# Two-layer hybrid trunk with convolution, spatial gating, expert lookup and final normalisation

A Trainium2 kernel in raw Bass, and a series of changes to it. Each change is traced through the code, then its result is given.

The kernel carries 288 token columns in eight feature chunks of 128 partitions through two layers and a final normalisation. Sync streams weight blocks into four slots of `raw`; the scalar engine writes their upper part to `w_hi`, vector and gpsimd write the remainder to `w_lo`, and the tensor engine forms each product from three matmuls into PSUM. The semaphores `raw_in`, `hi`, `lo`, `mm` and `evac` pass each block from one engine to the next, and `x_up` counts the `add_experts` and `add_gated` updates of the residual `x`. At the end the tensor engine sums squares in bank 4, the scalar engine writes their root to `root`, and the vector engine inverts it in place. Vector then writes six chunks of `t_op`, scalar and gpsimd write the last two, and sync stores `y_out`.

## The inputs

The reference program's inputs, by name, type and shape:

~~~text
x_prompt: float32 [1, 256, 1024]
x_sample: float32 [8, 4, 1024]
state_conv: float32 [2, 8, 2, 1024]
p_prompt: float32 [2, 1, 256, 256]
p_sample: float32 [2, 8, 4, 256]
ln1: float32 [2, 1024]
w_in: float32 [2, 1024, 7168]
ln_v: float32 [2, 1024]
w_s: float32 [2, 8, 128, 128]
b_s: float32 [2, 8, 128]
conv_w: float32 [2, 3, 1024]
w_a: float32 [2, 1024, 1024]
w_b: float32 [2, 1024, 1024]
w_o: float32 [2, 1024, 1024]
ln2: float32 [2, 1024]
w_q: float32 [2, 1024, 2048]
k1: float32 [2, 128, 128]
k2: float32 [2, 128, 128]
u_tab: float32 [2, 16384, 1024]
v_tab: float32 [2, 16384, 1024]
ln3: float32 [2, 1024]
w_pg: float32 [2, 1024, 1024]
w_ple: float32 [2, 256, 1024]
ln_f: float32 [1024]
~~~

## The kernel

This version passes the check below. Parts that the changes do not touch are left out, as marked.

~~~python
import concourse.bass as bass
from concourse import mybir
from contextlib import ExitStack
P = 128
DEPTH = 2
D = 1024
C = D // P
SEQ, DEC_B, DEC_S = 256, 8, 4
DEC = DEC_B * DEC_S
T = SEQ + DEC
CHUNK = 128
GROUPS = 8
HEADS = 8
KEYS = 128
TOPK = 16
D_PLE = 256
CP = D_PLE // P
EPS = 1e-6
TILES = SEQ // P
PER_BLOCK = P // DEC
S_BLOCKS = HEADS // PER_BLOCK
BLOCKS = S_BLOCKS + TILES * HEADS
PAIRS = BLOCKS // 2
PICKS = S_BLOCKS * TOPK
RING = 3
N_EXPERTS = KEYS * KEYS
W_SCALE = 32768.0
W_TINY = 2.0 ** -24
EXT = 2 + SEQ + DEC_B * (2 + DEC_S)
SEGS = ["v", "u", "c", "x", "b", "ga", "gb"]
Q_A = 14
Q_B = 16
Q_O = 18
Q_Q = 20
Q_U = 24
Q_V = Q_U + KEYS // 4
Q_PLE = Q_V + KEYS // 4
Q_PG = Q_PLE + 1
QUADS = Q_PG + 2
UNITS = 4 * QUADS
U_MIX = 16
GROUP = 4
N_GROUPS = SEQ // GROUP
PER_QUAD = N_GROUPS // U_MIX
U_ONLY = 3
U_TOP = KEYS // 4 - U_ONLY - U_MIX
N_FINE = 4 * (U_TOP + U_ONLY)
LOWS = KEYS + 1
E_MIX = 4 * (U_TOP + U_ONLY)
EVACS = UNITS - KEYS - 2 * 4
NORMS = 4
SQUARES = 4 * C
V_BANK = [0, 1, 2, 3, 5, 6, 7, 4]
OUT_BANK = [4, 5, 6, 7, 2, 3, 4, 5]
PLE_BANK = [0, 0, 6, 2]
GATE_BANK = [0, 1, 2, 3, 5, 6, 7, 3]
PREPS = 8 * C + CP
T_OPS = 4 * C
HALF = KEYS // 8
X_UNITS = C * T // SEQ
X_UPS = 2 * C
# ... lines 62 to 65 left out
ALU = mybir.AluOpType
ACT = mybir.ActivationFunctionType
AX = mybir.AxisListType
LOWEST = -3.0e38
def hybrid_trunk(nc, stream, u_rows, x_in, pe_in, conv_in, gains_in, ws_in, ws_blk_in, bias_in, keys_in,
                 y_out, conv_out, v_out):
    ctx = ExitStack()
    with ctx:
        def sb(name, shape, dt, where=ctx):
            return where.enter_context(nc.sbuf_tensor(name, shape, dt))
        def sem(name):
            return ctx.enter_context(nc.semaphore(name))
# ... lines 78 to 149 left out
        ps = ctx.enter_context(nc.psum_tensor("ps", [P, 8, 512], F32))
# ... lines 151 to 153 left out
        def small(at, n):
            return ps[:, 6, at:at + n]
# ... lines 156 to 160 left out
        x_keep = nc.dram_tensor("x_keep", (P, C * T), F32, kind="Internal").ap()
# ... lines 162 to 191 left out
        op_lo = sem("op_lo")
        plus = sem("plus")
        scaled = sem("scaled")
        sig = sem("sig")
        tr_ok = sem("tr_ok")
        tok_ok = sem("tok_ok")
        s_ok = sem("s_ok")
        s_used = sem("s_used")
        s_sum = sem("s_sum")
        part_hi = sem("part_hi")
        sq_dve = sem("sq_dve")
        sq_last = sem("sq_last")
        inv_ok = sem("inv_ok")
        scaled_x = sem("scaled_x")
        t_pool = sem("t_pool")
        x_up = sem("x_up")
        cx_ok = sem("cx_ok")
        after_ok = sem("after_ok")
        tap_ok = [sem(f"tap_ok{k}") for k in range(3)]
        sc_ok = sem("sc_ok")
        sc_in = sem("sc_in")
        top_ok = sem("top_ok")
        ex_ok = sem("ex_ok")
        rt_w = sem("rt_w")
        rT_ok = sem("rT_ok")
        rT_in = sem("rT_in")
        hot_eq = sem("hot_eq")
# ... lines 219 to 244 left out
        def flat(ap):
            return ap.rearrange("p a b -> p (a b)")
        def sample(ap):
            return ap.rearrange("p c (b s) -> p c b s", b=DEC_B)
        def unit_ap(tensor, k):
            return tensor[:, bass.ds(k, 1), :].rearrange("p o n -> p (o n)")
        @block.sync
        def _(sp):
            quads = stream.rearrange("(q j) p n -> j q p n", j=4)
            sp.dma_start(gains[:, :, :, :], gains_in).then_inc(gains_got, 16)
            sp.dma_start(raw[:, 0, :], quads[0, 0]).then_inc(raw_in[0], 16)
            for c in range(0, C, 2):
                sp.dma_start(x[:, c:c + 2, :], x_in[:, c:c + 2, :]).then_inc(x_got[c // 2], 16)
            for j in range(1, 4):
                sp.dma_start(raw[:, j, :], quads[j, 0]).then_inc(raw_in[j], 16)
            with sp.Fori(1, DEPTH * QUADS) as q:
                free = [sp.snap(q * 4 + (j - 3)) for j in range(4)]
                for j in range(4):
                    src = quads[j][bass.ds(q, 1)].rearrange("o p n -> (o p) n")
                    sp.wait_ge(lo, free[j])
                    sp.dma_start(raw[:, j, :], src).then_inc(raw_in[j], 16)
            for c in range(0, C, 2):
                if c < C - 2:
                    sp.wait_ge(t_ok, DEPTH * T_OPS + c + 2)
                else:
                    sp.wait_ge(t_pool, 2)
                sp.dma_start(y_out[:, c:c + 2, :], t_op[:, c:c + 2, :]).then_inc(out_y, 16)
        @block.gpsimd
        def _(pool):
            v_rows = stream.rearrange("k p n -> (k p) n")
            pool.iota(iota[:, :], [[1, P]], base=0, channel_multiplier=0,
                      allow_small_or_imprecise_dtypes=True).then_inc(const_pool, 1)
            pool.wait_ge(const_dve, 3)
            pool.affine_select(ident[:, :], ident[:, :], [[-1, P]], ALU.is_equal, 0.0, base=0,
                               channel_multiplier=1).then_inc(const_pool, 1)
            def sum_chunks(n, direct=0):
                acc = sq[:, 0, :]
                for k in range(1, C - direct):
                    pool.wait_ge(sq_ok, n + k + 1)
                    a = pool.tensor_tensor(acc, acc, sq[:, k, :], ALU.add)
                    if k < C - direct - 1:
                        pool.drain()
                a.then_inc(sum_ok, 1)
            for L in range(DEPTH):
                sum_chunks(L * SQUARES)
                pool.wait_ge(x_up, L * X_UPS + C)
                pool.sem_inc(passed, 1)
                pool.memset(ws_blk[:, :, :], 0.0)
# ... lines 293 to 312 left out
                sum_chunks(L * SQUARES + C)
                pool.wait_ge(t_ok, L * T_OPS + 2 * C)
                pool.sem_inc(passed, 1)
                pool.dma_start(v_out[bass.ds(L, 1)].rearrange("o p c t -> (o p) c t"),
                               t_op[:, :, SEQ:T]).then_inc(out_v, 16)
                pool.wait_ge(conv_got, L * 32 + 32)
                pool.sem_inc(passed, 1)
# ... lines 320 to 342 left out
                pool.dma_start(x_keep, flat(x[:, :, :])).then_inc(kept, 16)
                pool.wait_ge(lo, L * UNITS + 4 * Q_U + 2)
                pool.sem_inc(passed, 1)
                pool.sem_inc(lo_half, 2)
                def lower(k, lo_col, hi_col):
                    return pool.tensor_tensor(w_lo[:, k % 2, lo_col:hi_col], raw[:, k, lo_col:hi_col],
                                              w_hi[:, k % 2, lo_col:hi_col].bitcast(F32), ALU.subtract)
                with pool.Fori(0, U_TOP + U_ONLY) as i:
                    for j in range(4):
                        pool.wait_ge(hi_half, L * N_FINE + i * 4 + (j + 1))
                        lower((j + 2) % 4, 0, D // 2).then_inc(lo_half, 1)
                        pool.wait_ge(hi, L * UNITS + i * 4 + (4 * Q_U + j + 3))
                        lower((j + 2) % 4, D // 2, D).then_inc(lo, 1)
                def gather(k):
                    table, at = (u_rows, 0) if k < PICKS else (v_rows, 1)
# ... lines 358 to 367 left out
                def lower_unit(q, j):
                    pool.wait_ge(hi, L * UNITS + q * 4 + (j + 3))
                    lower((j + 2) % 4, 0, D // 2).then_inc(lo_half, 1)
                    lower((j + 2) % 4, D // 2, D).then_inc(lo, 1)
                with pool.Fori(Q_V - U_MIX, Q_V - 1) as q:
                    for j in range(4):
# ... lines 374 to 376 left out
                pool.wait_ge(evac, L * EVACS + (4 + 4 * Q_V))
                pool.sem_inc(passed, 1)
                pool.dma_start(pe_op[:, :, :], pe_in[bass.ds(L, 1)].rearrange("o p c t -> (o p) c t")
                               ).then_inc(pe_got, 16)
                for k in range(RING - 1, 2 * PICKS):
                    gather(k)
                    if k == PICKS:
                        pool.wait_ge(m_lo, L * KEYS + X_UNITS)
                        pool.sem_inc(passed, 1)
                        pool.dma_start(flat(x[:, :, :]), x_keep).then_inc(back, 16)
                pool.drain()
                sum_chunks(L * SQUARES + 3 * C, direct=C // 2)
            pool.wait_ge(scaled_x, 2)
            pool.wait_ge(inv_ok, 1)
            for c in range(C - 2, C):
                pool.tensor_tensor(t_op[:, c, :], t_op[:, c, :], root[:, :], ALU.mult).then_inc(t_pool, 1)
            pool.wait_ge(out_v, 16 * DEPTH)
            pool.wait_ge(out_c, 16 * DEPTH)
            pool.wait_ge(kept, 16 * DEPTH)
            pool.wait_ge(out_y, 16 * C // 2)
        @block.scalar
        def _(act):
            for _ in range(4):
                act.nop().then_inc(evac, 1)
            act.wait_ge(const_dve, 3)
            def squares(c):
                act.activation(sq[:, c, :], x[:, c, :], ACT.Square).then_inc(sq_ok, 1)
            act.activation(spare[:, :], eps[:, :], ACT.Copy)
            act.wait_ge(raw_in[0], 16)
            act.activation(w_hi[:, 0, :], raw[:, 0, :], ACT.Copy).then_inc(hi, 1)
            act.wait_ge(gains_got, 16)
            for c in range(C):
                act.wait_ge(x_got[c // 2], 16)
                act.activation(h_hi[:, c, :], x[:, c, :], ACT.Copy, scale=gains[:, 0, 0, c:c + 1]).then_inc(op_hi, 1)
            act.wait_ge(raw_in[1], 16)
            act.activation(w_hi[:, 1, :], raw[:, 1, :], ACT.Copy).then_inc(hi, 1)
            for c in range(C):
                squares(c)
            for L in range(DEPTH):
                q0 = L * QUADS
                u0 = L * UNITS
                def split(q, j):
                    act.wait_ge(raw_in[j], (q0 + q) * 16 + 16)
                    act.activation(w_hi[:, j % 2, :], raw[:, j, :], ACT.Copy).then_inc(hi, 1)
                def split_ple(j):
                    act.wait_ge(raw_in[j], (q0 + Q_PLE) * 16 + 16)
                    act.activation(w_hi[:, j % 2, 0:D // 2], raw[:, j, 0:D // 2], ACT.Copy).then_inc(hi, 1)
                def segment(q_first, quads, evacuate):
                    with act.Fori(0, quads) as i:
                        for j in range(4):
                            act.wait_ge(mm, u0 + i * 4 + (4 * q_first + j + 1))
                            evacuate(i, j).then_inc(evac, 1)
                            split(i + (q_first + (j + 2) // 4), (j + 2) % 4)
                def fine_quad(i, beside=None, back_to=None):
                    for j in range(4):
                        k = (j + 2) % 4
                        act.wait_ge(mm_half, L * N_FINE + i * 4 + (j + 1))
                        act.wait_ge(raw_in[k], (q0 + i) * 16 + (16 * (Q_U + (j + 2) // 4) + 16))
                        act.activation(w_hi[:, k % 2, 0:D // 2], raw[:, k, 0:D // 2], ACT.Copy
                                       ).then_inc(hi_half, 1)
                        if j == 0 and back_to is not None:
                            bring_table(back_to)
                        act.wait_ge(mm, u0 + i * 4 + (4 * Q_U + j + 1))
                        act.activation(w_hi[:, k % 2, D // 2:D], raw[:, k, D // 2:D], ACT.Copy
                                       ).then_inc(hi, 1)
# ... lines 442 to 445 left out
                def fine_segment(first, quads, beside=None):
                    with act.Fori(first, first + quads) as i:
                        fine_quad(i, beside)
                def bring_table(func):
                    act.activation(spare[:, :], eps[:, :], func)
                def mean_root(n):
                    bring_table(ACT.Sqrt)
                    act.wait_ge(ss_ok, L * NORMS + n)
                    act.activation(root[:, :], ps[:, 4, 0:T], ACT.Sqrt, bias=eps[:, 0:1],
                                   scale=1.0 / D).then_inc(rt_ok, 1)
                def upper(dst, src, scale=1.0):
                    act.activation(dst, src, ACT.Copy, scale=scale).then_inc(op_hi, 1)
                def gain(kind, c):
                    return gains[:, :, :, :].rearrange("p l k c -> p (l k c)")[:, bass.ds(L * (8 * C) + kind * C + c, 1)]
                def emptied(n):
                    act.wait_ge(evac, L * EVACS + (n + 5))
                def to_z(first, func):
                    def evacuate(i, j):
                        return act.activation(unit_ap(z, i * 4 + (first + j)), ps[:, j, 0:T], func)
                    return evacuate
                def step(q, j):
                    act.wait_ge(mm, u0 + q * 4 + (j + 1))
                    split(q + (j + 2) // 4, (j + 2) % 4)
                def gelu(n):
                    emptied(n)
                    return act.activation(unit_ap(z, n), unit_ap(z, n), ACT.Gelu_apprx_tanh)
# ... lines 472 to 507 left out
                def mixed(c):
                    act.wait_ge(s_used, L * GROUPS + (c + 1))
                    upper(h_hi[:, c, :], z[:, 8 + c, :])
# ... lines 511 to 579 left out
                def one_tiles(e, n):
                    return act.activation(mat[:, bass.ds(e, n), :].rearrange("p o t -> p (o t)"),
                                          ones[:, 0:1].to_broadcast([P, n * SEQ]), ACT.Copy)
# ... lines 583 to 591 left out
                def low_halves(g, b, of):
                    act.wait_ge(hot_up, L * N_GROUPS + g + 1)
                    for t in of:
                        act.activation(hots[b][:, 2, t, :], hots[b][:, 0, t, :], ACT.Copy,
                                       scale=routeT[:, 3, bass.ds(g * GROUP + t, 1)]).then_inc(hot_low, 1)
                def mixing_gelu(j):
                    act.activation(ps[:, j, 0:SEQ], ps[:, j, 0:SEQ], ACT.Gelu_apprx_tanh).then_inc(au_ok, 1)
                def mat_upper(e, j):
                    act.activation(h_hi[:, j, 0:SEQ], unit_ap(mat, e), ACT.Copy).then_inc(m_hi, 1)
                def rest_of_ones(u, j):
                    if j == 2:
                        act.wait_ge(rT_in, L + 1)
                        low_halves(0, 0, range(GROUP))
                    one_tiles((u - (E_MIX - 4)) * below + E_MIX, below)
# ... lines 606 to 645 left out
                def unit_done(q, j):
                    act.wait_ge(mm, u0 + (q * 4 + j + 1))
                def keep_sum(tile, half):
                    act.activation(v_sum[:, tile, half * 512:half * 512 + 512], ps[:, 4 + 2 * tile + half, :], ACT.Copy,
                                   scale=1.0 / W_SCALE).then_inc(sum_act, 1)
                for j in range(2):
                    act.wait_ge(v_half, L * KEYS + (KEYS - 3 + j))
                    act.wait_ge(raw_in[j + 2], (q0 + Q_PLE) * 16)
                    act.activation(w_hi[:, j, 0:D // 2], raw[:, j + 2, 0:D // 2], ACT.Copy).then_inc(v_hi, 1)
                    if j == 0:
                        mat_upper(KEYS - 1, 3)
                    unit_done(Q_PLE - 1, j)
                    act.activation(w_hi[:, j, D // 2:D], raw[:, j + 2, D // 2:D], ACT.Copy).then_inc(hi, 1)
                unit_done(Q_PLE - 1, 2)
                split_ple(0)
# ... lines 661 to 667 left out
                def gained(c):
                    act.wait_ge(x_up, L * X_UPS + (C + c + 1))
                    upper(b_hi[:, c, :], x[:, c, :], gain(3, c))
                def keep_ple(j):
                    for k in range(2):
                        a = act.activation(z[:, 2 * j + k, :], ps[:, PLE_BANK[j] + k, 0:T], ACT.Copy)
                    a.then_inc(evac, 1)
                def gate_upper(j):
                    act.wait_ge(raw_in[j], (q0 + Q_PG) * 16 + 16)
                    act.activation(w_hi[:, j, D // 2:D], raw[:, j, D // 2:D], ACT.Copy).then_inc(part_hi, 1)
                def gate_rest(j):
                    unit_done(Q_PLE, j + 2)
                    act.activation(w_hi[:, j, 0:D // 2], raw[:, j, 0:D // 2], ACT.Copy).then_inc(hi, 1)
                unit_done(Q_PLE, 0)
                split_ple(2)
# ... lines 683 to 686 left out
                unit_done(Q_PLE, 1)
                split_ple(3)
                keep_ple(1)
                gained(4)
                gained(5)
                gate_rest(0)
                gained(6)
                gained(7)
                gate_upper(1)
                keep_ple(2)
                gate_rest(1)
                keep_ple(3)
                for c in range(C // 2 - 1):
                    squares(c)
                act.activation(sq[:, C // 2 - 1, :], x[:, C // 2 - 1, :], ACT.Square).then_inc(sq_ok, 1 + C // 2)
                def sigmoid(c):
                    act.wait_ge(scaled, L * C + (c + 1))
                    act.activation(ps[:, GATE_BANK[c], 0:T], ps[:, GATE_BANK[c], 0:T], ACT.Sigmoid).then_inc(sig, 1)
                def next_operand(c):
                    act.wait_ge(x_up, L * X_UPS + (2 * C + c + 1))
                    if L < DEPTH - 1:
                        upper(h_hi[:, c, :], x[:, c, :], gain(7, c))
                    squares(c)
                step(Q_PG, 0)
                step(Q_PG, 1)
                mean_root(4)
                step(Q_PG, 2)
# ... lines 714 to 722 left out
                next_operand(2)
                for c in range(5, C):
                    if c == 5 or L < DEPTH - 1:
                        step(Q_PG + 1, c - 4)
                    sigmoid(c)
                    next_operand(c - 2)
                next_operand(C - 2)
                if L < DEPTH - 1:
                    next_operand(C - 1)
            act.activation(spare[:, :], eps[:, :], ACT.Sqrt)
            act.wait_ge(ss_ok, DEPTH * NORMS + 1)
            act.activation(root[:, :], ps[:, 4, 0:T], ACT.Sqrt, bias=eps[:, 0:1], scale=1.0 / D).then_inc(rt_ok, 1)
            act.wait_ge(x_up, DEPTH * X_UPS + C)
            for c in range(C - 2, C):
                act.activation(t_op[:, c, :], x[:, c, :], ACT.Copy, scale=gains[:, DEPTH - 1, 7, c:c + 1]
                               ).then_inc(scaled_x, 1)
        @block.vector
        def _(dve):
            dve.memset(ones[:, :], 1.0).then_inc(const_dve, 1)
            dve.memset(ident[:, :], 1.0).then_inc(const_dve, 1)
            dve.memset(eps[:, :], EPS).then_inc(const_dve, 1)
            for _ in range(2):
                dve.nop().then_inc(g_used, 1)
            dve.wait_ge(gains_got, 16)
            dve.sem_inc(x_up, C)
            def first_lower(j):
                dve.wait_ge(hi, j + 1)
                dve.tensor_tensor(w_lo[:, j, :], raw[:, j, :], w_hi[:, j, :].bitcast(F32),
                                  ALU.subtract).then_inc(lo, 1)
            first_lower(0)
            for c in range(C):
# ... lines 754 to 767 left out
            for L in range(DEPTH):
                u0 = L * UNITS
                def split(q, j):
                    dve.wait_ge(hi, u0 + q * 4 + (j + 1))
                    dve.tensor_tensor(w_lo[:, j % 2, :], raw[:, j, :], w_hi[:, j % 2, :].bitcast(F32),
                                      ALU.subtract).then_inc(lo, 1)
                def ahead(q, j):
                    split(q + (j + 2) // 4, (j + 2) % 4)
                def segment(q_first, quads):
                    dve.sem_inc(passed, 1)
                    with dve.Fori(0, quads) as i:
                        for j in range(4):
                            ahead(i + q_first, j)
                def gain(kind, c):
                    return gains[:, :, :, :].rearrange("p l k c -> p (l k c)")[:, bass.ds(L * (8 * C) + kind * C + c, 1)]
                def evacuated(quads):
                    dve.wait_ge(evac, L * EVACS + (4 + 4 * quads))
                def inverse_root(n):
                    dve.wait_ge(rt_ok, L * NORMS + n)
                    dve.reciprocal(root[:, :], root[:, :])
                    dve.drain()
                def normalised(kind, c, src):
                    dve.scalar_tensor_tensor(out=unit_ap(t_op, c), in0=unit_ap(src, c), scalar=gain(kind, c),
                                             in1=root[:, :], op0=ALU.mult, op1=ALU.mult).then_inc(t_ok, 1)
                def lower(n, c, hi_of, lo_of, src):
                    dve.wait_ge(op_hi, L * PREPS + n + 1)
                    dve.tensor_tensor(unit_ap(lo_of, c), unit_ap(src, c), unit_ap(hi_of, c).bitcast(F32),
                                      ALU.subtract).then_inc(op_lo, 1)
                def lower_scaled(n, c, kind, hi_of, lo_of):
                    dve.wait_ge(op_hi, L * PREPS + n + 1)
                    dve.scalar_tensor_tensor(out=lo_of[:, c, :], in0=x[:, c, :], scalar=gain(kind, c),
                                             in1=hi_of[:, c, :].bitcast(F32), op0=ALU.mult, op1=ALU.subtract
                                             ).then_inc(op_lo, 1)
                def evacuate(q, j, dst, factor):
                    dve.wait_ge(mm, u0 + q * 4 + (j + 1))
                    dve.tensor_tensor(dst, ps[:, j, 0:T], factor, ALU.mult).then_inc(evac, 1)
                def first_v(n):
                    dve.wait_ge(mm, u0 + (n + 1))
                    dve.tensor_tensor(z[:, n, :], ps[:, V_BANK[n], 0:T], root[:, :], ALU.mult).then_inc(evac, 1)
# ... lines 807 to 836 left out
                def biased(g):
                    dve.wait_ge(s_ok, L * GROUPS + (g + 1))
                    dve.tensor_tensor(ps[:, 4 + g % 4, 0:T], ps[:, 4 + g % 4, 0:T], bias[:, g, :],
                                      ALU.add).then_inc(s_sum, 1)
                def spatial(g):
                    dve.wait_ge(s_sum, L * GROUPS + (g + 1))
                    dve.tensor_tensor(z[:, 8 + g, :], ps[:, 4 + g % 4, 0:T], z[:, 8 + g, :],
                                      ALU.mult).then_inc(s_used, 1)
                def mixed_lower(c):
                    dve.wait_ge(op_hi, L * PREPS + (2 * C + c + 1))
                    dve.tensor_tensor(h_lo[:, c, :], z[:, 8 + c, :], h_hi[:, c, :].bitcast(F32),
                                      ALU.subtract).then_inc(op_lo, 1)
                def tap(k, c):
                    dve.wait_ge(tap_ok[k - 1], L * C + (c + 1))
                    dve.scalar_tensor_tensor(out=conv[:, c, 0:EXT - 2], in0=ext[:, c, k:EXT - 2 + k],
                                             scalar=taps[:, k, c:c + 1], in1=conv[:, c, 0:EXT - 2],
                                             op0=ALU.mult, op1=ALU.add).then_inc(tap_ok[k], 1)
# ... lines 854 to 1023 left out
                def matches(g, b):
                    grid = [P, 2, GROUP, P]
                    dve.tensor_tensor(hots[b][:, 0:2, :, :], iota_ps.unsqueeze(1).unsqueeze(1).to_broadcast(grid),
                                      routeT[:, 0:2, bass.ds(g * GROUP, GROUP)].unsqueeze(3).to_broadcast(grid),
                                      ALU.is_equal).then_inc(hot_eq, 1)
# ... lines 1029 to 1067 left out
                def mat_lower(e, j):
                    dve.wait_ge(m_hi, L * KEYS + e + 1)
                    dve.tensor_tensor(h_lo[:, j, 0:SEQ], unit_ap(mat, e), h_hi[:, j, 0:SEQ].bitcast(F32),
                                      ALU.subtract).then_inc(m_lo, 1)
# ... lines 1072 to 1088 left out
                def first_half(u):
                    lower_half(u, 0, lambda: dve.wait_ge(v_hi, L * (KEYS - 2) + (u + 1)), v_lo)
                def second_half(u):
                    lower_half(u, 1, lambda: dve.wait_ge(hi, u0 + (4 * Q_V + u + 3)), lo)
                def landed(k):
                    before = (2 * PICKS - k % RING + RING - 1) // RING
                    dve.wait_ge(ring_in[k % RING], L * (16 * before) + 16 * (k // RING + 1))
# ... lines 1096 to 1129 left out
                def ahead_ple(j):
                    dve.wait_ge(hi, u0 + (4 * Q_PLE + j + 1))
                    dve.tensor_tensor(w_lo[:, j % 2, 0:D // 2], raw[:, j, 0:D // 2],
                                      w_hi[:, j % 2, 0:D // 2].bitcast(F32), ALU.subtract).then_inc(lo, 1)
                def add_experts(c):
                    dve.wait_ge(turned, L * C + (c + 1))
                    dve.tensor_tensor(x[:, c, :], x[:, c, :], ps[:, OUT_BANK[c], 0:T], ALU.add).then_inc(x_up, 1)
                def ple_lower(c):
                    lower_scaled(7 * C + CP + c, c, 3, b_hi, b_lo)
# ... lines 1139 to 1178 left out
                for c in range(C // 2, C):
                    dve.tensor_tensor(sq[:, c, :], x[:, c, :], x[:, c, :], ALU.mult).then_inc(sq_dve, 1)
                def scale(c):
                    dve.wait_ge(mm, u0 + (Q_PG * 4 + c + 1))
                    dve.tensor_tensor(ps[:, GATE_BANK[c], 0:T], ps[:, GATE_BANK[c], 0:T], root[:, :], ALU.mult).then_inc(scaled, 1)
                def gate(c):
                    dve.wait_ge(sig, L * C + (c + 1))
                    dve.tensor_tensor(ps[:, GATE_BANK[c], 0:T], ps[:, GATE_BANK[c], 0:T], z[:, c, :], ALU.mult).then_inc(plus, 1)
                def add_gated(c):
                    dve.wait_ge(plus, L * C + (c + 1))
                    dve.tensor_tensor(x[:, c, :], x[:, c, :], ps[:, GATE_BANK[c], 0:T], ALU.add).then_inc(x_up, 1)
                def next_lower(c):
                    if L < DEPTH - 1:
                        lower_scaled(8 * C + CP + c, c, 7, h_hi, h_lo)
# ... lines 1193 to 1218 left out
                gate(C - 2)
                add_gated(C - 2)
                if L < DEPTH - 1:
                    ahead(Q_PG + 1, 3)
                gate(C - 1)
                add_gated(C - 1)
                next_lower(C - 3)
                next_lower(C - 2)
                next_lower(C - 1)
            dve.wait_ge(x_up, DEPTH * X_UPS + C)
            dve.tensor_tensor(sq[:, C - 1, :], x[:, C - 1, :], x[:, C - 1, :], ALU.mult).then_inc(sq_last, 1)
            dve.wait_ge(rt_ok, DEPTH * NORMS + 1)
            dve.reciprocal(root[:, :], root[:, :]).then_inc(inv_ok, 1)
            dve.drain()
            for c in range(C - 2):
                dve.scalar_tensor_tensor(out=t_op[:, c, :], in0=x[:, c, :], scalar=gains[:, DEPTH - 1, 7, c:c + 1],
                                         in1=root[:, :], op0=ALU.mult, op1=ALU.mult).then_inc(t_ok, 1)
        @block.tensor
        def _(pe):
            pe.wait_ge(const_dve, 3)
            pe.wait_ge(const_pool, 2)
            def sum_squares(n, direct=0):
                pe.wait_ge(sum_ok, n)
                m = pe.matmul(ps[:, 4, 0:T], ones[:, :], sq[:, 0, :], start=True, stop=(direct == 0))
                if direct:
                    pe.wait_ge(sq_dve, direct * ((n + NORMS - 1) // NORMS))
                for c in range(C - direct, C):
                    m = pe.matmul(ps[:, 4, 0:T], ones[:, :], sq[:, c, :], start=False, stop=(c == C - 1))
                m.then_inc(ss_ok, 1)
            for L in range(DEPTH):
                u0 = L * UNITS
                e0 = L * EVACS
                def product(out, j, col, rhs_hi, rhs_lo, first, last):
                    wh = w_hi[:, j % 2, col:col + P]
                    wl = w_lo[:, j % 2, col:col + P]
                    pe.matmul(out, wh, rhs_hi, start=first, stop=False)
                    pe.matmul(out, wh, rhs_lo, start=False, stop=False)
                    return pe.matmul(out, wl, rhs_hi, start=False, stop=last)
                def unit(q, j, evac_q, a_hi, a_lo):
                    pe.wait_ge(lo, u0 + q * 4 + (j + 1))
                    pe.wait_ge(evac, e0 + evac_q * 4 + (j + 1))
                    for c in range(C):
                        m = product(ps[:, j, 0:T], j, c * P, a_hi[:, c, :], a_lo[:, c, :], c == 0, c == C - 1)
                    m.then_inc(mm, 1)
                def segment(q_first, quads, a_hi=h_hi, a_lo=h_lo, skipped=0):
                    pe.sem_inc(passed, 1)
                    with pe.Fori(0, quads) as i:
                        for j in range(4):
                            unit(i + q_first, j, i + (q_first - skipped), a_hi, a_lo)
                def operand(n):
                    pe.wait_ge(op_lo, L * PREPS + n)
                def first_quad(q, n, skipped=0, a_hi=h_hi, a_lo=h_lo, squares=None,
                               order=range(C), until=(0, 0, 0, 0), squares_at=1, direct=0, after=0):
                    for j in range(after, 4):
                        if until[j]:
                            pe.wait_ge(evac, e0 + ((q - skipped) * 4 + until[j]))
                        pe.wait_ge(lo, u0 + (q * 4 + j + 1))
                        if q == 0:
                            pe.wait_ge(x_up, L * X_UPS + (j + 1 if j < 3 else C))
                        else:
                            pe.wait_ge(evac, e0 + ((q - skipped) * 4 + j + 1))
                        for k, c in enumerate(order):
                            if j == 0:
                                operand(n + k + 1)
                            m = product(ps[:, j, 0:T], j, c * P, a_hi[:, c, :], a_lo[:, c, :], k == 0, k == C - 1)
                        m.then_inc(mm, 1)
                        if j == squares_at and squares is not None:
                            sum_squares(L * NORMS + squares, direct)
                def unit_pair():
                    for j, chunks in ((0, range(5)), (1, range(3)), (0, range(5, C)), (1, range(3, C))):
                        pe.wait_ge(lo, u0 + (j + 1))
                        pe.wait_ge(x_up, L * X_UPS + (j + 1))
                        for c in chunks:
                            if j == 0:
                                operand(c + 1)
                            m = product(ps[:, j, 0:T], j, c * P, h_hi[:, c, :], h_lo[:, c, :], c == 0, c == C - 1)
                        if chunks[-1] == C - 1:
                            m.then_inc(mm, 1)
                if L:
                    unit_pair()
                first_quad(0, 0, squares=1, squares_at=2, after=2 if L else 0)
                for j in range(4):
                    pe.wait_ge(lo, u0 + (4 + j + 1))
                    if j == 3:
                        pe.wait_ge(evac, e0 + 5)
                    for c in range(C):
                        m = product(ps[:, V_BANK[4 + j], 0:T], j, c * P, h_hi[:, c, :], h_lo[:, c, :],
                                    c == 0, c == C - 1)
                    m.then_inc(mm, 1)
                segment(2, 2)
                first_quad(4, C, a_hi=b_hi, a_lo=b_lo, squares=2)
                segment(5, 1, b_hi, b_lo)
                pe.wait_ge(t_ok, L * T_OPS + 2 * C)
                def turn_rows(k):
                    n = P if k < 2 else DEC
# ... lines 1314 to 1372 left out
                operand(7 * C)
                def fine_segment(first, quads):
                    pe.sem_inc(passed, 1)
                    with pe.Fori(first, first + quads) as i:
                        for j in range(4):
                            pe.wait_ge(evac, e0 + i * 4 + (4 * Q_U + j + 1))
                            for c in range(C):
                                if c == 0:
                                    pe.wait_ge(lo_half, L * LOWS + i * 4 + (j + 1))
                                if c == C // 2:
                                    m.then_inc(mm_half, 1)
                                    pe.wait_ge(lo, u0 + i * 4 + (4 * Q_U + j + 1))
                                m = product(ps[:, j, 0:SEQ], j, c * P, h_hi[:, c, 0:SEQ], h_lo[:, c, 0:SEQ],
                                            c == 0, c == C - 1)
                            m.then_inc(mm, 1)
                fine_segment(0, U_TOP + 1)
                pe.wait_ge(rt_w, L + 1)
# ... lines 1390 to 1395 left out
                fine_segment(U_TOP + 1, U_ONLY - 1)
                def mixing_quad(i, groups_at):
                    done, k = 0, 0
                    for j in range(4):
                        pe.wait_ge(evac, e0 + i * 4 + (4 * (Q_U + U_TOP + U_ONLY) + j + 1))
                        for c in range(C):
                            if c == 0:
                                pe.wait_ge(lo_half, L * LOWS + i * 4 + (N_FINE + j + 1))
                            if c == C // 2:
                                pe.wait_ge(lo, u0 + i * 4 + (4 * (Q_U + U_TOP + U_ONLY) + j + 1))
                            m = product(ps[:, j, 0:SEQ], j, c * P, h_hi[:, c, 0:SEQ], h_lo[:, c, 0:SEQ],
                                        c == 0, c == C - 1)
                            if c == C - 1:
                                m.then_inc(mm, 1)
                            done += 1
                            if done in groups_at:
                                pe.wait_ge(g_used, L * N_GROUPS + i * PER_QUAD + (k + 1))
                                b = hots[k % 2]
                                for t in range(GROUP):
                                    pe.wait_ge(hot_low, (L * N_GROUPS + i * PER_QUAD) * GROUP + (k * GROUP + t + 1))
                                    out = ps[:, 4 + k % 2, t * P:t * P + P]
                                    pe.matmul(out, b[:, 1, t, :], b[:, 0, t, :], start=True, stop=False)
                                    m = pe.matmul(out, b[:, 1, t, :], b[:, 2, t, :], start=False, stop=True)
                                m.then_inc(g_ok, 1)
                                k += 1
                with pe.Fori(0, U_MIX - 1) as i:
                    mixing_quad(i, [8, 16, 24, 32])
                mixing_quad(U_MIX - 1, [7, 14, 21, 28])
                def expert_unit(q, j, e, first=False, last=False):
                    pe.wait_ge(m_lo, L * KEYS + e + 1)
                    for half in range(2):
                        if half == 0:
                            pe.wait_ge(v_lo, L * KEYS + e + 1)
                        else:
                            pe.wait_ge(lo, u0 + q * 4 + (j + 1))
                        for tile in range(TILES):
                            at = slice(tile * P, tile * P + P)
                            m_up = m_first[:, 0, at] if first else h_hi[:, j, at]
                            m_low = m_first[:, 1, at] if first else h_lo[:, j, at]
                            out = ps[:, 4 + 2 * tile + half, :]
                            wh = w_hi[:, j % 2, half * 512:half * 512 + 512]
                            wl = w_lo[:, j % 2, half * 512:half * 512 + 512]
                            pe.matmul(out, m_up, wh, start=first, stop=False)
                            pe.matmul(out, m_up, wl, start=False, stop=False)
                            m = pe.matmul(out, m_low, wh, start=False, stop=last)
                        if half == 0:
                            m.then_inc(v_half, 1)
                    m.then_inc(mm, 1)
                for j in range(4):
                    expert_unit(Q_V, j, j, first=(j == 0))
# ... lines 1446 to 1450 left out
                def ple_unit(j):
                    pe.wait_ge(lo, u0 + (4 * Q_PLE + j + 1))
                    for k in range(2):
                        for c in range(CP):
                            m = product(ps[:, PLE_BANK[j] + k, 0:T], j, (k * CP + c) * P,
                                        h_hi[:, 4 + c, :], h_lo[:, 4 + c, :], c == 0, c == CP - 1)
                    m.then_inc(mm, 1)
                def ple_kept(j):
                    pe.wait_ge(evac, e0 + (4 * (Q_PLE - KEYS // 4) + j + 5))
# ... lines 1460 to 1470 left out
                pe.wait_ge(sum_dve, L + 1)
                for c in range(6):
                    turn(c)
                ple_kept(0)
                ple_unit(1)
                for c in (6, 7):
                    pe.wait_ge(x_up, L * X_UPS + (C + c - 5))
                    turn(c)
                pe.wait_ge(x_up, L * X_UPS + (C + 4))
                ple_unit(2)
                pe.wait_ge(x_up, L * X_UPS + (C + 6))
                ple_unit(3)
                first_quad(Q_PG, 7 * C + CP, skipped=KEYS // 4, a_hi=b_hi, a_lo=b_lo, squares=4, until=(2, 0, 4, 0), direct=C // 2)
                for j in range(4):
                    pe.wait_ge(lo, u0 + (4 * (Q_PG + 1) + j + 1))
                    if j == 0:
                        pe.wait_ge(x_up, L * X_UPS + 2 * C)
                    if j == 3:
                        pe.wait_ge(x_up, L * X_UPS + (2 * C + 4))
                    for c in range(C):
                        m = product(ps[:, GATE_BANK[4 + j], 0:T], j, c * P, b_hi[:, c, :], b_lo[:, c, :], c == 0, c == C - 1)
                    m.then_inc(mm, 1)
            for c in range(C):
                if c < C - 1:
                    pe.wait_ge(sq_ok, DEPTH * SQUARES + c + 1)
                else:
                    pe.wait_ge(sq_last, 1)
                m = pe.matmul(ps[:, 4, 0:T], ones[:, :], sq[:, c, :], start=(c == 0), stop=(c == C - 1))
            m.then_inc(ss_ok, 1)
def kernel(x_prompt, x_sample, state_conv, p_prompt, p_sample, ln1, w_in, ln_v, w_s, b_s, conv_w, w_a, w_b,
           w_o, ln2, w_q, k1, k2, u_tab, v_tab, ln3, w_pg, w_ple, ln_f):
    import numpy as np
    import concourse.bacc as bacc
    from concourse.bass_utils import run_bass_kernel_spmd
    def lay(a):
        return np.ascontiguousarray(np.asarray(a))
    def tiles(w):
        w = np.asarray(w)
        k, n = w.shape
        return w.reshape(k // P, P, n // P, P).transpose(2, 1, 0, 3).reshape(n // P, P, k)
    at = {n: i * 1024 for i, n in enumerate(["u", "v", "b", "c", "x", "ga", "gb"])}
# ... lines 1512 to 1530 left out
    def tokens(prompt, sample):
        f = prompt.shape[-1]
        a = np.concatenate([np.asarray(prompt).reshape(SEQ, f), np.asarray(sample).reshape(DEC, f)])
        return lay(a.T.reshape(f // P, P, T).transpose(1, 0, 2))
    def per_feature(a):
        return np.asarray(a).reshape(C, P).T
# ... lines 1537 to 1559 left out
    ins = [nc.dram_tensor(n, a.shape, F32, kind="ExternalInput").ap() for n, a in arrays.items()]
    shapes = {"y_out": (P, C, T), "conv_out": (DEPTH, P, C, 2 + 2 * DEC_B),
              "v_out": (DEPTH, P, C, DEC)}
    outs = [nc.dram_tensor(n, sh, F32, kind="ExternalOutput").ap() for n, sh in shapes.items()]
# ... lines 1564 to 1572 left out
~~~

## The check

Each version is built for the chip and then run in the instruction-level simulator with its race detector on. The run must end, and the outputs must be finite and agree with the reference within bounds. A version can fail by a data race (a PSUM bank conflict among them), a semaphore race, a deadlock, NaN or inf, wrong values, a read of memory that it has not written, or a refusal by the build. The simulator fills memory that was never written with NaN and refuses most reads of bytes that still belong to an earlier tile.

## Change 1, to the kernel above

~~~diff
--- before.py
+++ after.py
@@ -203,6 +203,7 @@
         sq_last = sem("sq_last")
         inv_ok = sem("inv_ok")
         scaled_x = sem("scaled_x")
+        inv_copy = sem("inv_copy")
         t_pool = sem("t_pool")
         x_up = sem("x_up")
         cx_ok = sem("cx_ok")
@@ -387,7 +388,7 @@
                 pool.drain()
                 sum_chunks(L * SQUARES + 3 * C, direct=C // 2)
             pool.wait_ge(scaled_x, 2)
-            pool.wait_ge(inv_ok, 1)
+            pool.wait_ge(inv_copy, 1)
             for c in range(C - 2, C):
                 pool.tensor_tensor(t_op[:, c, :], t_op[:, c, :], root[:, :], ALU.mult).then_inc(t_pool, 1)
             pool.wait_ge(out_v, 16 * DEPTH)
@@ -736,6 +737,8 @@
             for c in range(C - 2, C):
                 act.activation(t_op[:, c, :], x[:, c, :], ACT.Copy, scale=gains[:, DEPTH - 1, 7, c:c + 1]
                                ).then_inc(scaled_x, 1)
+            act.wait_ge(inv_ok, 1)
+            act.activation(root[:, :], ps[:, 5, 0:T], ACT.Copy).then_inc(inv_copy, 1)
         @block.vector
         def _(dve):
             dve.memset(ones[:, :], 1.0).then_inc(const_dve, 1)
@@ -1228,11 +1231,11 @@
             dve.wait_ge(x_up, DEPTH * X_UPS + C)
             dve.tensor_tensor(sq[:, C - 1, :], x[:, C - 1, :], x[:, C - 1, :], ALU.mult).then_inc(sq_last, 1)
             dve.wait_ge(rt_ok, DEPTH * NORMS + 1)
-            dve.reciprocal(root[:, :], root[:, :]).then_inc(inv_ok, 1)
+            dve.reciprocal(ps[:, 5, 0:T], root[:, :]).then_inc(inv_ok, 1)
             dve.drain()
             for c in range(C - 2):
                 dve.scalar_tensor_tensor(out=t_op[:, c, :], in0=x[:, c, :], scalar=gains[:, DEPTH - 1, 7, c:c + 1],
-                                         in1=root[:, :], op0=ALU.mult, op1=ALU.mult).then_inc(t_ok, 1)
+                                         in1=ps[:, 5, 0:T], op0=ALU.mult, op1=ALU.mult).then_inc(t_ok, 1)
         @block.tensor
         def _(pe):
             pe.wait_ge(const_dve, 3)
~~~

The change writes the final reciprocal to `ps[:, 5, 0:T]`, has the vector loop read it there, and has the scalar engine copy it into `root` for gpsimd under a new semaphore `inv_copy`. Two things are to be checked: whether bank 5 of `ps` has no earlier access outstanding when the reciprocal writes it, and whether each access to `root` is ordered around the scalar engine's copy.

`GATE_BANK[4]` is 5, so in the last layer bank 5 carries gate chunk 4. `scale` waits on `mm` for the product, `gate` waits on `sig` for the sigmoid, and `add_gated` runs on the vector engine. `dve.wait_ge(x_up, DEPTH * X_UPS + C)` asks for 2 * 16 + 8 = 40, the count of the last update, and the closing square sum uses bank 4. The reciprocal finds bank 5 free.

`root` is written by the square root, read by the reciprocal behind `rt_ok`, and rewritten by the copy behind `inv_ok`. The loop no longer reads it, and gpsimd waits on `inv_copy`. Those accesses are ordered.

The copy reads `ps[:, 5, 0:T]`, and so do the loop's six instructions, both on all 128 partitions. Both sides are released by the same reciprocal: scalar through `inv_ok`, vector through `dve.drain()`, which concerns its own engine only. No loop instruction waits on `inv_copy`. The Trainium skill's PSUM page says two engines on one bank and quadrant collide, reads included, with no arbitration. The two reads of bank 5 race.

Verdict: it fails with a data race.

Result: the version failed with a data race.

~~~text
PsumBankConflict: PSUM bank conflict (core 0): DVE READ(ps) and the earlier Activation READ(ps) both use PSUM bank 5, partitions 0-31, and nothing orders them: the earlier instruction is Activation instruction #2677 and engine DVE is only synchronized with Activation instructions through #2674. Two engines may not access one 2048-byte PSUM bank within the same 32-partition quadrant at the same time, reads included and whether or not their bytes overlap (here partitions 0-127 on Activation and 0-127 on DVE): the bank is one single-ported RAM per partition and the hardware does not arbitrate. On trn2 the NEFF runs to completion and NRT reports TRAINIUM_NC_ERROR_TYPE_PSUM_COLLISION (NRT_EXEC_COMPLETED_WITH_ERR, code 1004), a colliding read can return corrupted data and a colliding Activation or DVE write is mostly dropped; measured for every pairing of a PE write, an Activation read or write and a DVE read or write in one block, clean across quadrants and across banks. Order the two with a semaphore wait, or put them on different banks. (neuron-cc's scheduler fences such pairs, in a pass concourse does not run; Tile serializes the accesses to each PSUM bank.)
[cut]
~~~

## Change 2, to the kernel above

~~~diff
--- before.py
+++ after.py
@@ -1228,7 +1228,7 @@
             dve.wait_ge(x_up, DEPTH * X_UPS + C)
             dve.tensor_tensor(sq[:, C - 1, :], x[:, C - 1, :], x[:, C - 1, :], ALU.mult).then_inc(sq_last, 1)
             dve.wait_ge(rt_ok, DEPTH * NORMS + 1)
-            dve.reciprocal(root[:, :], root[:, :]).then_inc(inv_ok, 1)
+            dve.reciprocal(ps[:, 5, 0:T], root[:, :]).then_inc(inv_ok, 1)
             dve.drain()
             for c in range(C - 2):
                 dve.scalar_tensor_tensor(out=t_op[:, c, :], in0=x[:, c, :], scalar=gains[:, DEPTH - 1, 7, c:c + 1],
~~~

The change sends the output of the final reciprocal to `ps[:, 5, 0:T]` and leaves the instructions after it as they were. Two things are to be checked: whether bank 5 of `ps` is free when the reciprocal writes it, and whether `root` holds the inverse root when the vector loop and gpsimd multiply by it.

Bank 5 is `GATE_BANK[4]`, last used for gate chunk 4. Its product is awaited through `mm` in `scale`, its sigmoid through `sig` in `gate`, and `add_gated` is the vector engine's own. `dve.wait_ge(x_up, DEPTH * X_UPS + C)` asks for 40, the full count, before the reciprocal, and the final square sum goes to bank 4. The write meets no other engine in bank 5.

`root` was last written by the scalar engine's `ACT.Sqrt` line, whose `rt_ok` the vector engine awaits. It holds r, the root of the mean square plus `EPS`. The reciprocal was the one later line that rewrote `root`; it now only reads it, and no line reads the inverse in bank 5.

The loop multiplies chunks 0 to 5 by `in1=root[:, :]`, that is by r in place of 1/r. Gpsimd, released by `inv_ok`, multiplies chunks 6 and 7 by the same r. Every chunk of `y_out` is off by r squared, for prompt and sample columns alike. The reads are ordered; the values are wrong.

Verdict: it gives wrong values.

Result: the version gave wrong values.

~~~text
output 0 (1, 256, 1024): relative error 1.990e+00 (under 2e-2 is asked for); farthest at (0, 170, 79): 140.19561767578125 for 43.52040100097656
output 1 (8, 4, 1024): relative error 1.901e+00 (under 2e-2 is asked for); farthest at (5, 2, 1018): -121.61756896972656 for -41.40129470825195
output 2 (2, 1, 2, 1024): relative error 4.808e-06 (under 2e-2 is asked for); farthest at (0, 0, 1, 154): 8.887165069580078 for 8.887228012084961
output 3 (2, 8, 2, 1024): relative error 6.179e-06 (under 2e-2 is asked for); farthest at (0, 5, 1, 983): 7.996159076690674 for 7.996249675750732
output 4 (2, 8, 4, 1024): relative error 2.894e-06 (under 2e-2 is asked for); farthest at (1, 6, 2, 11): 1.1741684675216675 for 1.1741257905960083
~~~

## Change 3, to the kernel above

~~~diff
--- before.py
+++ after.py
@@ -203,6 +203,7 @@
         sq_last = sem("sq_last")
         inv_ok = sem("inv_ok")
         scaled_x = sem("scaled_x")
+        inv_copy = sem("inv_copy")
         t_pool = sem("t_pool")
         x_up = sem("x_up")
         cx_ok = sem("cx_ok")
@@ -387,7 +388,7 @@
                 pool.drain()
                 sum_chunks(L * SQUARES + 3 * C, direct=C // 2)
             pool.wait_ge(scaled_x, 2)
-            pool.wait_ge(inv_ok, 1)
+            pool.wait_ge(inv_copy, 1)
             for c in range(C - 2, C):
                 pool.tensor_tensor(t_op[:, c, :], t_op[:, c, :], root[:, :], ALU.mult).then_inc(t_pool, 1)
             pool.wait_ge(out_v, 16 * DEPTH)
@@ -736,6 +737,8 @@
             for c in range(C - 2, C):
                 act.activation(t_op[:, c, :], x[:, c, :], ACT.Copy, scale=gains[:, DEPTH - 1, 7, c:c + 1]
                                ).then_inc(scaled_x, 1)
+            act.wait_ge(inv_ok, 1)
+            act.activation(root[:, :], ps[:, 5, 0:T], ACT.Copy).then_inc(inv_copy, 1)
         @block.vector
         def _(dve):
             dve.memset(ones[:, :], 1.0).then_inc(const_dve, 1)
@@ -1228,7 +1231,7 @@
             dve.wait_ge(x_up, DEPTH * X_UPS + C)
             dve.tensor_tensor(sq[:, C - 1, :], x[:, C - 1, :], x[:, C - 1, :], ALU.mult).then_inc(sq_last, 1)
             dve.wait_ge(rt_ok, DEPTH * NORMS + 1)
-            dve.reciprocal(root[:, :], root[:, :]).then_inc(inv_ok, 1)
+            dve.reciprocal(ps[:, 5, 0:T], root[:, :]).then_inc(inv_ok, 1)
             dve.drain()
             for c in range(C - 2):
                 dve.scalar_tensor_tensor(out=t_op[:, c, :], in0=x[:, c, :], scalar=gains[:, DEPTH - 1, 7, c:c + 1],
~~~

The change writes the final reciprocal to `ps[:, 5, 0:T]`, adds a scalar-engine copy of it into `root`, and makes gpsimd wait on `inv_copy` for that copy. Two things are to be checked: whether the vector loop's reads of `root` are ordered after the scalar engine's copy, and whether bank 5 of `ps` is free when the reciprocal writes it.

The reciprocal raises `inv_ok` when it ends. Behind `act.wait_ge(inv_ok, 1)` the scalar engine reads `ps[:, 5, 0:T]` and writes all 288 columns of `root`, raising `inv_copy`. On the vector engine the reciprocal is followed by `dve.drain()` and then by six instructions with `in1=root[:, :]`. The drain covers the vector engine's own work, and the only waiter on `inv_copy` is gpsimd.

From the reciprocal's end the copy and the loop therefore run side by side. The loop's last wait for the scalar engine is `rt_ok`, raised by the square root, before the two `scaled_x` activations and the copy. A chunk may read `root` as the plain root, as the inverse, or as a mixture while the copy is writing. The reads of `root` race with that write.

Bank 5 holds gate chunk 4 beforehand. `scale` awaits `mm`, `gate` awaits `sig`, and the wait for `x_up` at 40 covers `add_gated`, so the bank is free for the reciprocal. The loop does not touch bank 5, so this place holds.

Verdict: it fails with a data race.

Result: the version failed with a data race.

~~~text
RaceCondition: Single-core race (core 0)
READ(root) without proper synchronization with prior op WRITE(root) which is Activation instruction #2677, but this READ is only synchronized with Activation instructions through #2674.
Prior Instruction I-4651 : ACT Activation wait:S[inv_ok]>=1 out=[dt.float32@root_set:[[288, 128], [1, 288]]] in=[dt.float32@ps_set+2560:[[4096, 128], [1, 288]], 0, 1, 0] func=ActivationFunctionType.Copy  update:S[inv_copy]++1
[cut]
~~~

## Change 4, to the kernel above

~~~diff
--- before.py
+++ after.py
@@ -201,9 +201,6 @@
         part_hi = sem("part_hi")
         sq_dve = sem("sq_dve")
         sq_last = sem("sq_last")
-        inv_ok = sem("inv_ok")
-        scaled_x = sem("scaled_x")
-        t_pool = sem("t_pool")
         x_up = sem("x_up")
         cx_ok = sem("cx_ok")
         after_ok = sem("after_ok")
@@ -264,10 +261,7 @@
                     sp.wait_ge(lo, free[j])
                     sp.dma_start(raw[:, j, :], src).then_inc(raw_in[j], 16)
             for c in range(0, C, 2):
-                if c < C - 2:
-                    sp.wait_ge(t_ok, DEPTH * T_OPS + c + 2)
-                else:
-                    sp.wait_ge(t_pool, 2)
+                sp.wait_ge(t_ok, DEPTH * T_OPS + c + 2)
                 sp.dma_start(y_out[:, c:c + 2, :], t_op[:, c:c + 2, :]).then_inc(out_y, 16)
         @block.gpsimd
         def _(pool):
@@ -386,10 +380,6 @@
                         pool.dma_start(flat(x[:, :, :]), x_keep).then_inc(back, 16)
                 pool.drain()
                 sum_chunks(L * SQUARES + 3 * C, direct=C // 2)
-            pool.wait_ge(scaled_x, 2)
-            pool.wait_ge(inv_ok, 1)
-            for c in range(C - 2, C):
-                pool.tensor_tensor(t_op[:, c, :], t_op[:, c, :], root[:, :], ALU.mult).then_inc(t_pool, 1)
             pool.wait_ge(out_v, 16 * DEPTH)
             pool.wait_ge(out_c, 16 * DEPTH)
             pool.wait_ge(kept, 16 * DEPTH)
@@ -732,10 +722,6 @@
             act.activation(spare[:, :], eps[:, :], ACT.Sqrt)
             act.wait_ge(ss_ok, DEPTH * NORMS + 1)
             act.activation(root[:, :], ps[:, 4, 0:T], ACT.Sqrt, bias=eps[:, 0:1], scale=1.0 / D).then_inc(rt_ok, 1)
-            act.wait_ge(x_up, DEPTH * X_UPS + C)
-            for c in range(C - 2, C):
-                act.activation(t_op[:, c, :], x[:, c, :], ACT.Copy, scale=gains[:, DEPTH - 1, 7, c:c + 1]
-                               ).then_inc(scaled_x, 1)
         @block.vector
         def _(dve):
             dve.memset(ones[:, :], 1.0).then_inc(const_dve, 1)
@@ -1228,9 +1214,9 @@
             dve.wait_ge(x_up, DEPTH * X_UPS + C)
             dve.tensor_tensor(sq[:, C - 1, :], x[:, C - 1, :], x[:, C - 1, :], ALU.mult).then_inc(sq_last, 1)
             dve.wait_ge(rt_ok, DEPTH * NORMS + 1)
-            dve.reciprocal(root[:, :], root[:, :]).then_inc(inv_ok, 1)
+            dve.reciprocal(root[:, :], root[:, :])
             dve.drain()
-            for c in range(C - 2):
+            for c in range(C):
                 dve.scalar_tensor_tensor(out=t_op[:, c, :], in0=x[:, c, :], scalar=gains[:, DEPTH - 1, 7, c:c + 1],
                                          in1=root[:, :], op0=ALU.mult, op1=ALU.mult).then_inc(t_ok, 1)
         @block.tensor
~~~

The change gives the last two chunks of the final normalisation to the vector loop and removes the scalar and gpsimd steps with `inv_ok`, `scaled_x` and `t_pool`. Two things are to be checked: whether `t_ok` reaches each count that sync waits for only after the matching chunks of `t_op` are written, and whether `root` holds the finished reciprocal when all `C` chunks read it.

`T_OPS` is 32, so the layers account for `DEPTH * T_OPS` = 64 counts of `t_ok`, and the diff leaves them alone. The closing loop now has eight trips; trip c writes `t_op[:, c, :]` and raises `t_ok` to 64 + c + 1 on completion, in the vector engine's queue order. Sync waits for 66, 68, 70 and 72 before storing chunks 0-1, 2-3, 4-5 and 6-7. Each count is reached only with its second chunk written, and 72 is reached by trip 7. Four stores still raise `out_y` to 64, which gpsimd awaits. `inv_ok`, `scaled_x` and `t_pool` have lost both their increments and their waits.

The reciprocal stands behind `dve.wait_ge(rt_ok, DEPTH * NORMS + 1)`, so the square root has been written. `dve.drain()` stands between it and the loop; the Trainium skill's PSUM page says a drain waits until the engine is fully idle. All eight trips read the inverse. Their `x` is final too, because `x_up` was awaited at 40, and no other engine writes `root` afterwards. Chunks 6 and 7 of `t_op` have a new writer, but the removed scalar writes stood behind `x_up` at 40 and right after the square root that raises `rt_ok`, and the vector loop stands behind both, so whatever those writes were ordered after is also done before the loop.

Verdict: it passes the check.

Result: the version passed the check.

## Change 5, on top of change 4

~~~diff
--- before.py
+++ after.py
@@ -260,6 +260,9 @@
                     src = quads[j][bass.ds(q, 1)].rearrange("o p n -> (o p) n")
                     sp.wait_ge(lo, free[j])
                     sp.dma_start(raw[:, j, :], src).then_inc(raw_in[j], 16)
+            for j in range(2):
+                sp.wait_ge(lo, DEPTH * UNITS + (j - 3))
+                sp.dma_start(raw[:, j, :], quads[j, 0]).then_inc(raw_in[j], 16)
             for c in range(0, C, 2):
                 sp.wait_ge(t_ok, DEPTH * T_OPS + c + 2)
                 sp.dma_start(y_out[:, c:c + 2, :], t_op[:, c:c + 2, :]).then_inc(out_y, 16)
~~~

The change adds, after the main loop on sync, two more loads from `quads[j, 0]` into slots 0 and 1 of `raw`, each behind a wait on `lo`. Two things are to be checked: whether the waits on `lo` cover the last reads of those slots of `raw`, and whether the extra increments of `raw_in` leave every other wait and the kernel's end sound.

A slot of `raw` is read by a scalar `split` and then by the subtraction that waits on `hi` and raises `lo`. The main loop's `free[j]` is `q * 4 + (j - 3)`; at q = `DEPTH * QUADS` = 182 it gives 725 and 726, exactly the new waits. The tensor engine's last quad waits for `u0 + (4 * (Q_PG + 1) + j + 1)` = 364 + 360 + j + 1, so 725 and 726 are that quad's units 0 and 1. Splits of a further quad stand under `L < DEPTH - 1`. Slots 0 and 1 have no later reader, and `lo` goes on to 728, so sync is released.

`raw_in[0]` and `raw_in[1]` stand at 182 * 16 = 2912 and go to 2928. The largest wait, `split` on quad 181, asks for 2912, and every wait is `wait_ge`. Each slot's load was consumed before `lo` reached that slot's count, 725 or 726, so no two loads share a semaphore in flight. The source `quads[j, 0]` is only read. The stores of `y_out` follow the two loads on sync's queue, behind `t_ok`, and gpsimd's closing waits include `out_y` at 64 for those stores, so the kernel's end is likely sound.

Verdict: it passes the check.

Result: the version passed the check.

## Change 6, on top of change 5

~~~diff
--- before.py
+++ after.py
@@ -1263,7 +1263,7 @@
                             pe.wait_ge(evac, e0 + ((q - skipped) * 4 + until[j]))
                         pe.wait_ge(lo, u0 + (q * 4 + j + 1))
                         if q == 0:
-                            pe.wait_ge(x_up, L * X_UPS + (j + 1 if j < 3 else C))
+                            pe.wait_ge(x_up, L * X_UPS + (C // 2 + j + 1))
                         else:
                             pe.wait_ge(evac, e0 + ((q - skipped) * 4 + j + 1))
                         for k, c in enumerate(order):
@@ -1273,19 +1273,7 @@
                         m.then_inc(mm, 1)
                         if j == squares_at and squares is not None:
                             sum_squares(L * NORMS + squares, direct)
-                def unit_pair():
-                    for j, chunks in ((0, range(5)), (1, range(3)), (0, range(5, C)), (1, range(3, C))):
-                        pe.wait_ge(lo, u0 + (j + 1))
-                        pe.wait_ge(x_up, L * X_UPS + (j + 1))
-                        for c in chunks:
-                            if j == 0:
-                                operand(c + 1)
-                            m = product(ps[:, j, 0:T], j, c * P, h_hi[:, c, :], h_lo[:, c, :], c == 0, c == C - 1)
-                        if chunks[-1] == C - 1:
-                            m.then_inc(mm, 1)
-                if L:
-                    unit_pair()
-                first_quad(0, 0, squares=1, squares_at=2, after=2 if L else 0)
+                first_quad(0, 0, squares=1, squares_at=2)
                 for j in range(4):
                     pe.wait_ge(lo, u0 + (4 + j + 1))
                     if j == 3:
@@ -1408,8 +1396,8 @@
                                 m.then_inc(g_ok, 1)
                                 k += 1
                 with pe.Fori(0, U_MIX - 1) as i:
-                    mixing_quad(i, [8, 16, 24, 32])
-                mixing_quad(U_MIX - 1, [7, 14, 21, 28])
+                    mixing_quad(i, [7, 15, 23, 31])
+                mixing_quad(U_MIX - 1, [5, 12, 19, 26])
                 def expert_unit(q, j, e, first=False, last=False):
                     pe.wait_ge(m_lo, L * KEYS + e + 1)
                     for half in range(2):
@@ -1469,23 +1457,14 @@
                 ple_unit(2)
                 pe.wait_ge(x_up, L * X_UPS + (C + 6))
                 ple_unit(3)
-                first_quad(Q_PG, 7 * C + CP, skipped=KEYS // 4, a_hi=b_hi, a_lo=b_lo, squares=4, until=(2, 0, 4, 0), direct=C // 2)
+                first_quad(Q_PG, 7 * C + CP, skipped=KEYS // 4, a_hi=b_hi, a_lo=b_lo, squares=4, until=(2, 0, 4, 0), direct=2)
                 for j in range(4):
                     pe.wait_ge(lo, u0 + (4 * (Q_PG + 1) + j + 1))
-                    if j == 0:
-                        pe.wait_ge(x_up, L * X_UPS + 2 * C)
-                    if j == 3:
-                        pe.wait_ge(x_up, L * X_UPS + (2 * C + 4))
+                    pe.wait_ge(x_up, L * X_UPS + (2 * C + j + 1))
                     for c in range(C):
-                        m = product(ps[:, GATE_BANK[4 + j], 0:T], j, c * P, b_hi[:, c, :], b_lo[:, c, :], c == 0, c == C - 1)
+                        m = product(ps[:, j, 0:T], j, c * P, b_hi[:, c, :], b_lo[:, c, :], c == 0, c == C - 1)
                     m.then_inc(mm, 1)
-            for c in range(C):
-                if c < C - 1:
-                    pe.wait_ge(sq_ok, DEPTH * SQUARES + c + 1)
-                else:
-                    pe.wait_ge(sq_last, 1)
-                m = pe.matmul(ps[:, 4, 0:T], ones[:, :], sq[:, c, :], start=(c == 0), stop=(c == C - 1))
-            m.then_inc(ss_ok, 1)
+            sum_squares(DEPTH * NORMS + 1, direct=2)
 def kernel(x_prompt, x_sample, state_conv, p_prompt, p_sample, ln1, w_in, ln_v, w_s, b_s, conv_w, w_a, w_b,
            w_o, ln2, w_q, k1, k2, u_tab, v_tab, ln3, w_pg, w_ple, ln_f):
     import numpy as np
~~~

The change rewrites tensor-engine scheduling: it drops `unit_pair`, alters `x_up` waits and `mixing_quad` positions, puts the second gate quad in banks `j`, and uses `sum_squares` with `direct=2`. Two things are to be checked: whether `scale`, `sigmoid`, `gate` and `add_gated` use the banks that quad writes, and whether gpsimd's `sum_chunks` brings `sum_ok` to each awaited count with the chunks `sum_squares` expects.

The second gate quad now writes `ps[:, j, 0:T]`, banks 0 to 3, while `scale`, sigmoid, `gate` and `add_gated` index `GATE_BANK[c]`, which is 5, 6, 7 and 3 for chunks 4 to 7. Chunks 4 to 6 would be taken from banks this quad never wrote. That is one fault, but the quad is issued after `first_quad(Q_PG, ...)`, whose `squares_at` of 1 runs `sum_squares` earlier.

There, in layer 0, `sum_ok` is awaited at 4, and gpsimd's `sum_chunks` with `direct=C // 2` folds chunks 0 to 3. With `direct=2`, `sum_squares` then waits for `sq_dve` at 2 * ((4 + 3) // 4) = 2 and reads `sq[:, 6, :]` and `sq[:, 7, :]`. The vector loop still runs `range(C // 2, C)`, raising `sq_dve` once each for chunks 4, 5, 6 and 7.

A count of 2 covers chunks 4 and 5 only. The matmul on chunk 6 is unordered with the vector engine's write of it: a data race. Chunks 4 and 5 also drop out of the sum, and the final `sum_squares` asks for a ninth `sum_ok`, later still.

Verdict: it fails with a data race.

Result: the version failed with a data race.

~~~text
RaceCondition: Single-core race (core 0)
READ(ext) without proper synchronization with prior op WRITE(ext) which is DVE instruction #1445, but this READ is only synchronized with DVE instructions through #1444.
Prior Instruction I-7319 : DVE TensorTensor out=[dt.float32@ext_set+1836:[[2448, 128], [1, 288]]] in=[dt.float32@x_set+1728:[[2304, 128], [1, 288]], dt.float32@x_set+1728:[[2304, 128], [1, 288]]] op=AluOpType.mult  update:S[sq_dve]++1
Current Instruction I-13199 :  PE Matmult wait:S[sq_dve]>=2 out=[dt.float32@ps_set+2048:[[4096, 128], [1, 288]]] in=[dt.float32@ext_set+1836:[[2448, 128], [1, 288]], dt.float32@ones_set:[[128, 128], [1, 128]]] start_tensor_calc=False stop_tensor_calc=False tile_size=(128, 128) tile_position=(0, 0) 
~~~
